# A change to a kernel

A Trainium2 kernel in raw Bass for eight cores. Each change is traced through the code before it is run; then its result is given, and at the end why.

## The inputs

From the reference program:

~~~python
D_MODEL = 1024
BATCH = 8
SEQ = 2048
DEPTH = 1
DEC_BATCH = 128
DEC_SEQ = 8
S5_WIDTH = D_MODEL // 2
S5_GROUP = 16
S5_GROUPS = S5_WIDTH // S5_GROUP
S5_STATE = 64
GM_WIDTH = D_MODEL // 2
GM_HEADS = 8
GM_HEAD_DIM = GM_WIDTH // GM_HEADS
CHUNK = 128
D_FF = ((8 * D_MODEL // 3 + 127) // 128) * 128
CONV_W = 3
IN_COLS = S5_WIDTH + 2 * GM_WIDTH + 2 * D_MODEL
EPS = 1e-6
def setup_inputs(seed: int = 0) -> dict:
    key = jax.random.key(seed)
    ks = jax.random.split(key, 40)
    f32 = jnp.float32
    def nrm(k, shape, scale):
        return jax.random.normal(k, shape, f32) * scale
    n_idx = jnp.arange(S5_STATE, dtype=f32)
    return {
        'x_prompt': nrm(ks[0], (BATCH, SEQ, D_MODEL), 1.0),
        'x_sample': nrm(ks[1], (DEC_BATCH, DEC_SEQ, D_MODEL), 1.0),
        'c_prompt': nrm(ks[2], (BATCH, D_MODEL), 1.0),
        'c_sample': nrm(ks[3], (DEC_BATCH, D_MODEL), 1.0),
        'state_ssm_re': nrm(ks[4], (DEPTH, DEC_BATCH, S5_GROUPS, S5_STATE), 0.5),
        'state_ssm_im': nrm(ks[5], (DEPTH, DEC_BATCH, S5_GROUPS, S5_STATE), 0.5),
        'state_ffn_conv': nrm(ks[6], (DEPTH, DEC_BATCH, CONV_W - 1, 2 * D_FF), 1.0),
        'norm1_g': 1.0 + nrm(ks[7], (DEPTH, D_MODEL), 0.02),
        'norm2_g': 1.0 + nrm(ks[8], (DEPTH, D_MODEL), 0.02),
        'w_ada': nrm(ks[9], (DEPTH, D_MODEL, 6 * D_MODEL), 0.3 * D_MODEL ** -0.5),
        'b_ada': nrm(ks[10], (DEPTH, 6 * D_MODEL), 0.02),
        'w_in': nrm(ks[11], (DEPTH, D_MODEL, IN_COLS), D_MODEL ** -0.5),
        's5_a_re': -0.5 + nrm(ks[12], (DEPTH, S5_GROUPS, S5_STATE), 0.01),
        's5_a_im': jnp.pi * n_idx + nrm(ks[13], (DEPTH, S5_GROUPS, S5_STATE), 0.01),
        's5_log_dt': jax.random.uniform(ks[14], (DEPTH, S5_GROUPS), f32, math.log(1e-3), math.log(1e-1)),
        's5_b_re': nrm(ks[15], (DEPTH, S5_GROUPS, S5_STATE, S5_GROUP), (2.0 * S5_GROUP) ** -0.5),
        's5_b_im': nrm(ks[16], (DEPTH, S5_GROUPS, S5_STATE, S5_GROUP), (2.0 * S5_GROUP) ** -0.5),
        's5_c_re': nrm(ks[17], (DEPTH, S5_GROUPS, S5_GROUP, S5_STATE), (2.0 * S5_STATE) ** -0.5),
        's5_c_im': nrm(ks[18], (DEPTH, S5_GROUPS, S5_GROUP, S5_STATE), (2.0 * S5_STATE) ** -0.5),
        's5_d': nrm(ks[19], (DEPTH, S5_GROUPS, S5_GROUP), 0.5),
        'w_s5_glu': nrm(ks[20], (DEPTH, S5_WIDTH, 2 * D_MODEL), S5_WIDTH ** -0.5),
        'b_s5_glu': nrm(ks[21], (DEPTH, 2 * D_MODEL), 0.02),
        'gm_ln_g': 1.0 + nrm(ks[22], (DEPTH, GM_WIDTH), 0.02),
        'gm_ln_b': nrm(ks[23], (DEPTH, GM_WIDTH), 0.02),
        'gm_w_sp': nrm(ks[24], (DEPTH, GM_HEADS, CHUNK, CHUNK), CHUNK ** -0.5),
        'gm_b_sp': 1.0 + nrm(ks[25], (DEPTH, GM_HEADS, CHUNK), 0.02),
        'w_gm_out': nrm(ks[26], (DEPTH, GM_WIDTH, D_MODEL), GM_WIDTH ** -0.5),
        'w_out': nrm(ks[27], (DEPTH, D_MODEL, D_MODEL), D_MODEL ** -0.5),
        'w_up': nrm(ks[28], (DEPTH, D_MODEL, 2 * D_FF), D_MODEL ** -0.5),
        'w_conv': nrm(ks[29], (DEPTH, CONV_W, 2 * D_FF), CONV_W ** -0.5),
        'b_conv': nrm(ks[30], (DEPTH, 2 * D_FF), 0.02),
        'w_down': nrm(ks[31], (DEPTH, D_FF, D_MODEL), D_FF ** -0.5),
        'final_g': 1.0 + nrm(ks[32], (D_MODEL,), 0.02),
    }
~~~

## The kernel

This version passes the check below. Parts that the changes do not touch are left out, as marked.

~~~python
import contextlib
import math
import numpy as np
import concourse.bass as bass
import concourse.mybir as mybir
from concourse.bass_utils import run_bass_kernel_spmd
F32 = mybir.dt.float32
BF16 = mybir.dt.bfloat16
I32 = mybir.dt.int32
AF = mybir.ActivationFunctionType
ALU = mybir.AluOpType
NCORES = 8
D = 1024
T = 2176
NT = 17
# ... lines 16 to 19 left out
TBS = [(0, 512), (512, 512), (1024, 512), (1536, 512), (2048, 128)]
# ... lines 21 to 27 left out
    def sem(self, name):
        s = self.nc.alloc_semaphore(name=name)
        self.used.append(s)
        return s
# ... lines 32 to 37 left out
def stage_front(nc, K):
    pb, pp, ident, hT, uT = K.pb, K.pp, K.ident, K.hT, K.uT
    with contextlib.ExitStack() as ph:
        def mk(name, shape, dt=F32):
            return ph.enter_context(nc.sbuf_tensor(name, list(shape), dt))
        spare = {"h": [K.hT[:].rearrange("p k t -> p (k t)").bitcast(F32), 0], "y": [K.gy5T[:].rearrange("p a b c -> p (a b c)").bitcast(F32), 0],
                 "p": [K.pastT[:].rearrange("p a b c -> p (a b c)"), 0]}
        def lend(home, rows, cols):
            ap, at = spare[home]
            spare[home][1] = at + cols
            return ap[0:rows, at:at + cols]
# ... lines 49 to 61 stand in the diff
        wcn = lend("h", 44, 512).rearrange("p (a b) -> p a b", a=4); bgn = lend("h", 16, 128)
        acol = mk("acol", [128, 3, 16]); dcol = mk("dcol", [128, 4])
        Bre = lend("p", 128, 256).rearrange("p (a b) -> p a b", a=16); Bim = lend("p", 128, 256).rearrange("p (a b) -> p a b", a=16)
        CTr = mk("CTr", [128, 16, 16]); CTi = mk("CTi", [128, 16, 16]); nCTi = mk("nCTi", [128, 16, 16])
# ... lines 66 to 68 left out
        APr = mk("APr", [128, 9, 16]); APi = mk("APi", [128, 9, 16])
        nr = mk("s5nr", [128, 16]); den = mk("s5den", [128, 16]); t16 = mk("s5t16", [128, 16])
        cr = mk("s5cr", [128, 16]); ci = mk("s5ci", [128, 16])
        bbr = lend("p", 128, 256).rearrange("p (a b) -> p a b", a=16); bbi = lend("h", 128, 256).rearrange("p (a b) -> p a b", a=16)
        WP = [lend("y", 128, 2048).rearrange("p (s r a b c) -> p s r a b c", s=2, r=2, a=16, b=2) for i in range(2)]
# ... lines 74 to 89 stand in the diff
        s_c, s_mb = K.sem("p_c_in"), K.sem("p_mod_bias_in")
        s_an, s_C, s_B, s_col = K.sem("p_s5_rows_in"), K.sem("p_C_in"), K.sem("p_B_in"), K.sem("p_columns_in")
        s_wad = [K.sem("p_wada_slot%d" % i) for i in range(2)]
        s_wU = K.sem("p_wU_in")
        s_io, s_zero = K.sem("p_iota"), K.sem("p_zeroed")
        s_v = K.sem("p_dve_step")
        s_id, s_ld = K.sem("p_ident"), K.sem("p_log_dt_rows")
        s_silu, s_acol, s_CT, s_cT, s_wc = K.sem("p_silu"), K.sem("p_s5_columns"), K.sem("p_C_turned"), K.sem("p_cT"), K.sem("p_columns")
        s_dt, s_mag, s_exp = K.sem("p_dt"), K.sem("p_exp_argument"), K.sem("p_exp")
# ... lines 99 to 116 stand in the diff
            return ap.unsqueeze(1).to_broadcast([128, 2, 16, 16])
        def p2(AP, j0):
            return AP[:, j0:j0 + 2, :].unsqueeze(3).to_broadcast([128, 2, 16, 16])
        with nc.Block() as block:
            @block.sync
            def _(e):
# ... lines 123 to 130 left out
                for gi in range(2):
                    sl = slice(gi * 64, (gi + 1) * 64)
                    e.dma_start(out=Bre[sl], in_=K.bre.rearrange("(pr gi) p h -> gi p pr h", gi=2)[gi]).then_inc(s_B, 16)
                    e.dma_start(out=Bim[sl], in_=K.bim.rearrange("(pr gi) p h -> gi p pr h", gi=2)[gi]).then_inc(s_B, 16)
                e.dma_start(out=bada, in_=K.bada.rearrange("(o n) -> o n", o=1)[:, 0:2048].to_broadcast([17, 2048])).then_inc(s_mb, 16)
                e.dma_start(out=g1r, in_=K.g1.rearrange("(o n) -> o n", o=1).to_broadcast([17, D])).then_inc(s_mb, 16)
                for t in range(NX):
                    e.dma_start(out=xt[t][:], in_=K.x[t * 128:(t + 1) * 128, :]).then_inc(s_x[t], 16)
                for k in range(3):
# ... lines 140 to 158 stand in the diff
                    if j >= 2:
                        e.wait_ge(s_mps, j - 1)
                    e.dma_start(out=wad[j % 2][:], in_=cw(K.wada[:, j * 512:(j + 1) * 512])).then_inc(s_wad[j % 2], 16)
                e.iota(io_i, [[1, 128]], base=0, channel_multiplier=-1).then_inc(s_io, 1)
                load_ada(0)
                load_ada(1)
# ... lines 165 to 218 stand in the diff
                e.wait_ge(s_ld, 1)
                for k in range(3):
                    e.transpose(pb[0][:, k * 16:(k + 1) * 16], an[:, k, :, :].rearrange("p a b -> p (a b)"), ident[0:16, 0:16])
                e.transpose(pb[0][:, 48:52], dn, ident[0:4, 0:4]).then_inc(s_tps, 1)
# ... lines 223 to 225 left out
                ins.then_inc(s_tps, 1)
                e.wait_ge(s_C, 64)
                for ri in range(2):
# ... lines 229 to 238 stand in the diff
                    if j >= 2:
                        e.wait_ge(s_mrow, j - 1)
                    for k in range(8):
                        ins = e.matmul(pb[j % 2][0:17, :], K.cT[:, k, :], wad[j % 2][:, k, :], start=(k == 0), stop=(k == 7))
                    ins.then_inc(s_mps, 1)
                def la_kc(sg):
                    e.wait_ge(s_wp, sg + 1)
                    for jj in range(2):
                        i = 2 * sg + jj
                        if i >= 2:
                            e.wait_ge(s_la, i - 1)
                        for q in range(4):
                            for ri in range(2):
                                ins = e.transpose(pp[2 + i % 2][:, (2 * q + ri) * 128:(2 * q + ri + 1) * 128],
                                                  WP[sg % 2][:, jj, ri, 4 * q:4 * q + 4, :, :].rearrange("p a b c -> p (a b c)"), ident[:])
                        ins.then_inc(s_lps, 1)
                        if i >= 2:
                            e.wait_ge(s_kc, i - 1)
                        for q in range(4):
                            for ri in range(2):
                                ins = e.matmul(pb[2 + i % 2][:, q * 128:(q + 1) * 128], WP[sg % 2][:, jj, ri, 4 * q:4 * q + 4, :, :].rearrange("p a b c -> p (a b c)"),
                                               CP[:, ri, 4 * q:4 * q + 4, :, :].rearrange("p a b c -> p (a b c)"), start=(ri == 0), stop=(ri == 1))
                        ins.then_inc(s_kps, 1)
                e.wait_ge(s_acol, 2)
# ... lines 263 to 300 stand in the diff
                e.activation(ct, ct, AF.Silu).then_inc(s_silu, 1)
                e.wait_ge(s_tps, 1)
                e.copy(acol[:], pb[0][:, 0:48].rearrange("p (a b) -> p a b", b=16)).then_inc(s_acol, 1)
                e.copy(dcol[:], pb[0][:, 48:52]).then_inc(s_acol, 1)
# ... lines 305 to 316 left out
                for gi in range(2):
                    sl = halves[gi]
                    e.copy(CTr[sl], src[0][gi]).then_inc(s_CT, 1)
                    e.copy(CTi[sl], src[1][gi]).then_inc(s_CT, 1)
                    e.activation(nCTi[sl], src[1][gi], AF.Identity, scale=-1.0).then_inc(s_CT, 1)
                e.wait_ge(s_zero, 1)
                for gi in range(2):
# ... lines 324 to 367 stand in the diff
                def tt(out, a, b, op):
                    nonlocal n
                    if n:
                        e.wait_ge(s_v, n)
                    e.tensor_tensor(out, a, b, op).then_inc(s_v, 1)
                    n += 1
                def ts(out, a, x, y, op0, op1=None):
                    nonlocal n
                    if n:
                        e.wait_ge(s_v, n)
                    if op1 is None:
                        e.tensor_scalar(out, a, x, None, op0).then_inc(s_v, 1)
                    else:
                        e.tensor_scalar(out, a, x, y, op0, op1).then_inc(s_v, 1)
                    n += 1
# ... lines 383 to 388 left out
                def frac(a, b, ii, last=None):
                    cp(ii, a)
                    cp(b, ii)
                    tt(a, a, b, ALU.subtract)
                    ts(b, a, 0.0, 1.0, ALU.is_lt, ALU.mult)
                    if last is None:
                        tt(a, a, b, ALU.add)
                    else:
                        e.wait_ge(s_v, n)
                        e.tensor_tensor(a, a, b, ALU.add).then_inc(last, 1)
                def cmul(o_re, o_im, a_re, a_im, b_re, b_im, shape):
                    m = int(np.prod(shape))
                    v1 = c1[:, 0:m]; v2 = c2[:, 0:m]
                    if len(shape) == 2:
                        v1 = v1.rearrange("p (a b) -> p a b", b=shape[1]); v2 = v2.rearrange("p (a b) -> p a b", b=shape[1])
# ... lines 404 to 409 left out
                def bck(ap16, m):
                    return ap16.unsqueeze(1).to_broadcast([128, m, 16])
                def mod_row(j):
# ... lines 413 to 424 stand in the diff
                    j0 = 6 - 2 * sg
                    e.wait_ge(s_v, n)
                    if sg:
                        e.wait_ge(s_wp, sg)
# ... lines 429 to 433 left out
                    for ri, op in ((0, ALU.subtract), (1, ALU.add)):
                        e.wait_ge(s_v, n - 2 + 2 * ri if ri == 0 else n)
                        for gi in range(2):
# ... lines 437 to 441 left out
                            else:
                                ins.then_inc(s_wp, 1)
                def kc(i):
                    tau = i_pow(i)
                    bank = pb[2 + i % 2][:].rearrange("p (q c) -> p q c", q=4)
                    m16 = bm16.unsqueeze(1).to_broadcast([128, 4, 128])
                    e.wait_ge(s_kps, i + 1)
# ... lines 449 to 467 stand in the diff
                tt(th[:], aim, dt[:], ALU.mult)
# ... lines 469 to 474 stand in the diff
                cp(ix[:], ix_i[:])
                tt(den[:], are, are, ALU.mult)
# ... lines 477 to 479 left out
                e.reciprocal(den[:], den[:]).then_inc(s_v, 1)
# ... lines 481 to 486 left out
                tt(APr[:, 1, :], mag[:], cs, ALU.mult)
                tt(APi[:, 1, :], mag[:], sn, ALU.mult)
# ... lines 489 to 496 stand in the diff
                tt(cr[:], nr[:], are, ALU.mult)
                tt(t16[:], APi[:, 1, :], aim, ALU.mult)
# ... lines 499 to 501 left out
                tt(t16[:], nr[:], aim, ALU.mult)
                tt(ci[:], ci[:], t16[:], ALU.subtract)
# ... lines 504 to 555 stand in the diff
    pb, ident, uT, gy5T, fin_p = K.pb, K.ident, K.uT, K.gy5T, K.fin_p
    with contextlib.ExitStack() as ph:
        def mk(name, shape, dt=F32):
            return ph.enter_context(nc.sbuf_tensor(name, list(shape), dt))
        LA, LC, KC, small = K.LA, K.LC, K.KC, K.small
        wad = [mk("wadB%d" % i, [128, 8, 512], BF16) for i in range(2)]
        bada = [mk("badaB%d" % i, [17, 512]) for i in range(2)]
        g2r = gy5T[0:17, 3, :, :].rearrange("p c s -> p (c s)").bitcast(F32)[:, 0:D]
        mrow = [mk("mrowB%d" % i, [17, 512]) for i in range(2)]
# ... lines 565 to 582 left out
        s_mps, s_mev, s_mst, s_mrow = K.sem("s_mod_psum"), K.sem("s_mod_evict"), K.sem("s_mod_step"), K.sem("s_mod_row")
# ... lines 584 to 592 left out
        s_v = [K.sem("s_dve_pair%d" % i) for i in range(2)]
# ... lines 594 to 664 left out
                def mod(j):
                    e.wait_ge(s_wad[j % 2], 16 * (j // 2 + 1))
                    if j:
                        e.wait_ge(s_mev, j)
                    for k in range(8):
                        ins = e.matmul(pb[6][0:17, :], K.cT[:, k, :], wad[j % 2][:, k, :], start=(k == 0), stop=(k == 7))
                    ins.then_inc(s_mps, 1)
# ... lines 672 to 823 left out
    pb, ident, hT, ygT = K.pb, K.ident, K.hT, K.ygT
    with contextlib.ExitStack() as ph:
        def mk(name, shape, dt=F32):
            return ph.enter_context(nc.sbuf_tensor(name, list(shape), dt))
# ... lines 828 to 846 left out
        s_ups = K.sem("g_u_psum"); s_u = K.sem("g_u")
# ... lines 848 to 850 left out
        s_mps = K.sem("g_mix_psum"); s_mix = K.sem("g_mix"); s_yg = K.sem("g_yg")
# ... lines 852 to 1016 left out
    pb, hT, ygT, gy5Tf, mergedT, bgl = K.pb, K.hT, K.ygT, K.gy5Tf, K.mergedT, K.bgl
    with contextlib.ExitStack() as ph:
        def mk(name, shape, dt=F32):
            return ph.enter_context(nc.sbuf_tensor(name, list(shape), dt))
# ... lines 1021 to 1105 left out
    pb, pp, mergedT, hT = K.pb, K.pp, K.mergedT, K.hT
    with contextlib.ExitStack() as ph:
        def mk(name, shape, dt=F32):
            return ph.enter_context(nc.sbuf_tensor(name, list(shape), dt))
        NX = 4
        wo = mk("wo", [128, 8, D], BF16)
        gate = [mk("gm_bc%d" % i, [128, D]) for i in range(2)]
        sh = [mk("sh2_bc%d" % i, [128, D]) for i in range(2)]
        gs = [mk("gs2_bc%d" % i, [128, D]) for i in range(2)]
        xt = [mk("xtB%d" % i, [128, D]) for i in range(NX)]
        yg = [mk("yg%d" % i, [128, D]) for i in range(2)]
        xg = mk("xg", [128, D])
        hr = [mk("hrB%d" % i, [128, D], BF16) for i in range(2)]
        eps = mk("eps_b", [128, 1])
        s_w = [K.sem("o_w_half%d" % i) for i in range(2)]
        s_bc = K.sem("o_mod_bc_in")
        s_x = [K.sem("o_x_slot%d" % i) for i in range(NX)]
        s_st = [K.sem("o_store_slot%d" % i) for i in range(NX)]
        s_v = K.sem("o_dve_step")
        s_ps, s_gx, s_x1 = K.sem("o_psum"), K.sem("o_gated"), K.sem("o_x1")
        s_sq, s_sd, s_rc = K.sem("b_sumsq"), K.sem("b_std"), K.sem("b_rstd")
        s_gn, s_h, s_tr, s_ev = K.sem("b_gained"), K.sem("b_rows"), K.sem("b_turned"), K.sem("b_hT")
        def ss(t):
            return K.rs_all[:, NT + t:NT + t + 1]
# ... lines 1130 to 1223 left out
NA, NB, NS = 1024, 1020, 136
def stage_ffn(nc, K):
    pp, ident, h2T, wc, bcv, past = K.pp, K.ident, K.hT, K.wc, K.bcv, K.pastT
    with contextlib.ExitStack() as ph:
        def mk(name, shape, dt=F32):
            return ph.enter_context(nc.sbuf_tensor(name, list(shape), dt))
# ... lines 1230 to 1241 left out
        eps = mk("eps", [128, 1])
        gf = [mk("gf_bc%d" % i, [128, D]) for i in range(2)]
        fg = mk("fg_bc", [128, D])
        s_bc = K.sem("f_gates_in")
# ... lines 1246 to 1260 left out
        s_sq, s_sd, s_rc, s_y = K.sem("f_sumsq"), K.sem("f_std"), K.sem("f_rstd"), K.sem("f_y")
# ... lines 1262 to 1561 left out
def build_program():
# ... lines 1563 to 1569 left out
    with contextlib.ExitStack() as st:
        K = Kern(nc, st)
        K.x = din("x", [T, D])
        K.c = din("c", [17, D])
        K.sre = din("sre", [16, 2048])
        K.sim = din("sim", [16, 2048])
        K.scv = din("scv", [32, 2 * DFF])
        K.g1 = din("norm1_g", [D])
        K.g2 = din("norm2_g", [D])
        K.wada = din("w_ada", [D, 6 * D])
        K.bada = din("b_ada", [6 * D])
        K.win = din("w_in", [D, 3584])
        K.are = din("s5_a_re", [32, 64])
        K.aim = din("s5_a_im", [32, 64])
        K.ldt = din("s5_log_dt", [32])
        K.bre = din("s5_b_re", [32, 64, 16])
        K.bim = din("s5_b_im", [32, 64, 16])
        K.cre = din("s5_c_re", [32, 16, 64])
        K.cim = din("s5_c_im", [32, 16, 64])
        K.sd = din("s5_d", [32, 16])
        K.wglu = din("w_s5_glu", [512, 2048])
        K.bglu = din("b_s5_glu", [2048])
        K.lng = din("gm_ln_g", [512])
        K.lnb = din("gm_ln_b", [512])
        K.wsp = din("gm_w_sp", [8, 128, 128])
        K.bsp = din("gm_b_sp", [8, 128])
        K.wgo = din("w_gm_out", [512, D])
        K.wout = din("w_out", [D, D])
        K.wup = din("w_up", [D, 2 * DFF])
        K.wcv = din("w_conv", [3, 2 * DFF])
        K.bcvd = din("b_conv", [2 * DFF])
        K.wdn = din("w_down", [DFF, D])
        K.fg = din("final_g", [D])
        K.y = dout("y", [T, D])
        K.pre = dout("p_re", [32, 64])
        K.pim = dout("p_im", [32, 64])
        K.pcv = dout("p_conv", [2, 2 * DFF])
        K.sreo = dout("s_re", [16, 2048])
        K.simo = dout("s_im", [16, 2048])
        K.scvo = dout("s_conv", [32, 2 * DFF])
        K.sv = dout("s_v", [128, 512])
        K.x1d = scratch("x1_scratch", [T, D])
        K.scr_tab = scratch("scr_tab", [128, 2, 16, 256])
        K.modrow = scratch("mod_rows", [17, 6 * D])
        K.pp = [st.enter_context(nc.psum_tensor("pp%d" % i, [128, 1024], F32)) for i in range(4)]
        K.pb = [K.pp[i // 2][:, (i % 2) * 512:(i % 2 + 1) * 512] for i in range(8)]
        K.ident = K.sb("ident", [128, 128])
        K.identb = K.sb("identb", [128, 128], BF16)
        K.pastT = K.sb("pastT", [128, 44, 17, 2])
        K.wc = K.sb("wc", [128, 44, 3])
        K.bcv = K.sb("bcv", [128, 44])
        K.bgl = K.sb("bgl", [128, 16])
        K.rs_all = K.sb("rs_all", [128, 4 * NT])
        K.junk = K.sb("junk", [128, D], BF16)
        K.hT = K.sb("hT", [128, 8, T], BF16)
        with contextlib.ExitStack() as mix:
            def mk(name, shape, dt=F32):
                return mix.enter_context(nc.sbuf_tensor(name, list(shape), dt))
# ... lines 1628 to 1668 left out
        sl = slice(16 * i, 16 * i + 16)
# ... lines 1670 to 1690 left out
    s_v = np.concatenate([r[i]["s_v"].reshape(16, 8, 512) for i in range(NCORES)], axis=0)[None]
    outs = (y_p, y_s, p_re, p_im, p_cv, s_re, s_im, s_cv, s_v)
    return tuple(np.ascontiguousarray(o, dtype=np.float32) for o in outs)
~~~

## The check

Each version is built for the chip and then run in the instruction-level simulator with its race detector on. The run must end, and the outputs must be finite and agree with the reference within bounds. A version can fail by a data race, a semaphore race, a deadlock, NaN or inf, wrong values, a read of memory that it has not written, or a refusal by the build. The simulator fills memory that was never written with NaN and refuses most reads of bytes that still belong to an earlier tile.

## Change 1, to the kernel above

~~~diff
--- before.py
+++ after.py
@@ -49,13 +49,12 @@
         ct = lend("h", 17, D)
         wad = [mk("wad%d" % i, [128, 8, 512], BF16) for i in range(2)]
         bada = lend("h", 17, 2048); g1r = lend("h", 17, D)
-        mrow = [lend("h", 17, 512) for i in range(2)]
-        gs = [mk("gs_bc%d" % i, [128, D]) for i in range(2)]
-        sh = [mk("sh_bc%d" % i, [128, D]) for i in range(2)]
-        wU = mk("wU", [128, 8, 512], BF16)
-        NX = 3
+        mrow = [lend("h", 17, 512) for i in range(4)]
+        modT = mk("modT", [128, 16, 17])
+        wU = wad[0]
+        NX = 8
         xt = [mk("xt%d" % i, [128, D]) for i in range(NX)]
-        hr = [mk("hr%d" % i, [128, D], BF16) for i in range(2)]
+        dg = [mk("dg%d" % i, [128, 128]) for i in range(NX)]
         eps = mk("eps_a", [128, 1]); nhalf = mk("nhalf", [128, 1])
         an = lend("h", 16, 384).rearrange("p (a b c) -> p a b c", a=3, b=2); ldn = lend("h", 16, 2); dn = lend("h", 4, 128)
         Cn = [lend("h", 128, 512).rearrange("p (a b c) -> p a b c", a=4, b=2) for i in range(2)]
@@ -74,16 +73,15 @@
         CP = mk("CP", [128, 2, 16, 2, 16])
         wvt = mk("wvt", [128, 2048])
         wv = [wvt[:, i * 512:(i + 1) * 512].rearrange("p (s a b) -> p s a b", s=2, a=16) for i in range(4)]
-        tp1 = mk("tp1", [128, 1024])
-        lv = [tp1[:, i * 512:(i + 1) * 512].rearrange("p (s a b) -> p s a b", s=2, a=16) for i in range(2)]
-        bm16 = lend("h", 128, 128); ktmp = lend("h", 128, 512).rearrange("p (a b) -> p a b", a=4)
-        ti1, ti2, io_i = (lend("h", 128, 128).bitcast(I32) for i in range(3))
+        smt = [wvt[:, i * 512:(i + 1) * 512].rearrange("p (k n j) -> p k n j", k=4, j=8) for i in range(2)]
+        bm16 = mk("bm16", [128, 128])[:]; ktmp = mk("ktmp", [128, 4, 128])
+        ti1, ti2, io_i = (mk("s5ti%d" % i, [128, 128], I32)[:] for i in range(3))
         ix_i = mk("ix_i", [128, 16], I32); ix = mk("ix", [128, 16])
         ph2 = mk("ph2", [128, 2, 16]); phB = mk("phB", [128, 16]); phI = mk("phI", [128, 16], I32)
-        F = mk("F", [128, 2, 2, 16, 16]); FB = wvt[:, 0:1024]
+        F = mk("F", [128, 3, 16, 16]); FB = wvt[:, 0:768]
         E = [mk("E%d" % i, [128, 1024]) for i in range(2)]
-        FI = E[0][:].bitcast(I32)
-        Ff = F[:].rearrange("p a b c d -> p (a b c d)")
+        FI = E[0][:, 0:768].bitcast(I32)
+        Ff = F[:].rearrange("p a b c -> p (a b c)")
         are, aim = acol[:, 0, :], acol[:, 1, :]
         sn, cs = ang[:, 0, :], ang[:, 1, :]
         R8 = K.small[:, 0, :]
@@ -99,18 +97,15 @@
         s_ang, s_sin = K.sem("p_angle"), K.sem("p_sin")
         s_tps = K.sem("p_turned_psum")
         s_mps, s_mrow = K.sem("p_mod_psum"), K.sem("p_mod_row")
-        s_rowo = [K.sem("p_mod_row_out%d" % i) for i in range(2)]
-        s_bc = K.sem("p_mod_bc_in")
-        s_pw = K.sem("p_powers")
+        s_rtp, s_modT = K.sem("p_mod_turned"), K.sem("p_modT")
         s_wp, s_lps, s_kps, s_la, s_kc = K.sem("p_WP"), K.sem("p_LA_psum"), K.sem("p_KC_psum"), K.sem("p_LA"), K.sem("p_KC")
-        s_lc = K.sem("p_LC_step")
-        s_fa, s_fs = K.sem("p_factor_angle"), K.sem("p_factor_sin")
-        s_tb = K.sem("p_table_step")
-        s_tbo = [K.sem("p_table_out%d" % i) for i in range(2)]
+        s_fa = K.sem("p_factor_angle")
+        s_ta, s_ts = K.sem("p_table_angle"), K.sem("p_table_sin")
+        s_to = [K.sem("p_table_out%d" % i) for i in range(2)]
         s_x = [K.sem("a_x_slot%d" % i) for i in range(NX)]
-        s_sq, s_sd, s_rc = K.sem("a_sumsq"), K.sem("a_std"), K.sem("a_rstd")
-        s_gn, s_h, s_tr, s_ev = K.sem("a_gained"), K.sem("a_rows"), K.sem("a_turned"), K.sem("a_hT")
-        s_ups, s_ua, s_ud = K.sem("u_psum"), K.sem("u_evict_act"), K.sem("u_evict_dve")
+        s_sq, s_sd, s_rc, s_dg = K.sem("a_sumsq"), K.sem("a_std"), K.sem("a_rstd"), K.sem("a_diag")
+        s_tr, s_eva, s_evd, s_smp = K.sem("a_turned"), K.sem("a_hT_act"), K.sem("a_hT_dve"), K.sem("a_sample_gained")
+        s_ups, s_ua = K.sem("u_psum"), K.sem("u_evict")
         def ss(t):
             return K.rs_all[:, t:t + 1]
         def w2(ap):
@@ -140,19 +135,19 @@
                     e.dma_start(out=wcn[:, k, :], in_=K.wcv[k].rearrange("(c p) -> c p", p=128)).then_inc(s_col, 16)
                 e.dma_start(out=wcn[:, 3, :], in_=K.bcvd.rearrange("(c p) -> c p", p=128)).then_inc(s_col, 16)
                 e.dma_start(out=bgn, in_=K.bglu.rearrange("(c p) -> c p", p=128)).then_inc(s_col, 16)
-                for j in range(4):
-                    e.wait_ge(s_mrow, j + 1)
-                    e.dma_start(out=K.modrow[:, j * 512:(j + 1) * 512], in_=mrow[j % 2]).then_inc(s_rowo[j % 2], 16)
-                    if j % 2:
-                        e.wait_ge(s_rowo[0], 8 * (j + 1))
-                        e.wait_ge(s_rowo[1], 8 * (j + 1))
-                        dst = sh if j == 1 else gs
-                        c0 = (j // 2) * D
-                        e.dma_start(out=dst[0][:], in_=K.modrow[0:1, c0:c0 + D].to_broadcast([128, D])).then_inc(s_bc, 16)
-                        e.dma_start(out=dst[1][:], in_=K.modrow[1:17, c0:c0 + D].unsqueeze(1).to_broadcast([16, 8, D])).then_inc(s_bc, 16)
+                def table_out(qq):
+                    for ti in range(2):
+                        e.wait_ge(s_ts, 2 * qq + ti + 1)
+                        e.dma_start(out=K.scr_tab[:, ti, qq * 4:(qq + 1) * 4, :], in_=E[ti][:].rearrange("p (a c) -> p a c", c=256)).then_inc(s_to[ti], 16)
                 for t in range(NX, NT):
-                    e.wait_ge(s_h, t - NX + 1)
+                    e.wait_ge(s_tr, 8 * ((t - NX) // 4 + 1))
                     e.dma_start(out=xt[t % NX][:], in_=K.x[t * 128:(t + 1) * 128, :]).then_inc(s_x[t % NX], 16)
+                    if t == 11 or t == 15:
+                        table_out(t // 4 - 2)
+                table_out(2)
+                table_out(3)
+                e.wait_ge(s_to[0], 64)
+                e.wait_ge(s_to[1], 64)
             @block.gpsimd
             def _(e):
                 def load_ada(j):
@@ -165,54 +160,10 @@
                 e.iota(ti1, [[1, 8], [0, 16]], base=0, channel_multiplier=0).then_inc(s_io, 1)
                 e.iota(ti2, [[0, 128]], base=0, channel_multiplier=1).then_inc(s_io, 1)
                 e.iota(ix_i[:], [[1, 16]], base=0, channel_multiplier=0).then_inc(s_io, 1)
-                e.memset(CP[:], 0.0).then_inc(s_zero, 1)
-                e.memset(WP[0], 0.0).then_inc(s_zero, 1)
-                e.memset(WP[1], 0.0).then_inc(s_zero, 1)
-                e.memset(K.LC[:], 0.0).then_inc(s_zero, 1)
                 load_ada(2)
                 load_ada(3)
+                e.wait_ge(s_mps, 3)
                 e.dma_start(out=wU[:], in_=cw(K.win[:, 0:512])).then_inc(s_wU, 16)
-                e.wait_ge(s_zero, 4)
-                e.wait_ge(s_pw, 1)
-                e.wait_ge(s_CT, 6)
-                n = 0
-                for jg in range(4):
-                    for ri in range(2):
-                        x_, y_ = (CTr, CTi) if ri == 0 else (nCTi, CTr)
-                        if n:
-                            e.wait_ge(s_lc, n)
-                        e.tensor_tensor(lv[0], p2(APr, 2 * jg + 1), w2(x_[:]), ALU.mult).then_inc(s_lc, 1)
-                        e.tensor_tensor(lv[1], p2(APi, 2 * jg + 1), w2(y_[:]), ALU.mult).then_inc(s_lc, 1)
-                        n += 2
-                        e.wait_ge(s_lc, n)
-                        for gi in range(2):
-                            sl = slice(gi * 64, (gi + 1) * 64)
-                            e.tensor_tensor(K.LC[sl, 2 * jg:2 * jg + 2, ri, :, gi * 16:(gi + 1) * 16], lv[0][sl], lv[1][sl], ALU.subtract).then_inc(s_lc, 1)
-                            n += 1
-                e.wait_ge(s_fs, 1)
-                e.wait_ge(s_lc, n)
-                m = 0
-                v1 = tp1[:].rearrange("p (a b c) -> p a b c", b=16, c=16)
-                for qq in range(4):
-                    q4 = slice(4 * qq, 4 * qq + 4)
-                    S1, C1 = (F[:, i, 0, q4, :].unsqueeze(2).to_broadcast([128, 4, 16, 16]) for i in range(2))
-                    S16, C16 = (F[:, i, 1, q4, :].unsqueeze(3).to_broadcast([128, 4, 16, 16]) for i in range(2))
-                    for ti, (a0, b0, a1, b1, op) in enumerate(((S16, C1, C16, S1, ALU.add), (C16, C1, S16, S1, ALU.subtract))):
-                        if m:
-                            e.wait_ge(s_tb, m)
-                        if qq:
-                            e.wait_ge(s_tbo[ti], 16 * qq)
-                        v0 = E[ti][:].rearrange("p (a b c) -> p a b c", b=16, c=16)
-                        e.tensor_tensor(v0, a0, b0, ALU.mult).then_inc(s_tb, 1)
-                        e.tensor_tensor(v1, a1, b1, ALU.mult).then_inc(s_tb, 1)
-                        m += 2
-                        e.wait_ge(s_tb, m)
-                        e.tensor_tensor(E[ti][:], E[ti][:], tp1[:], op).then_inc(s_tb, 1)
-                        m += 1
-                        e.wait_ge(s_tb, m)
-                        e.dma_start(out=K.scr_tab[:, ti, qq * 4:(qq + 1) * 4, :], in_=E[ti][:].rearrange("p (a c) -> p a c", c=256)).then_inc(s_tbo[ti], 16)
-                e.wait_ge(s_tbo[0], 64)
-                e.wait_ge(s_tbo[1], 64)
             @block.tensor
             def _(e):
                 e.wait_ge(s_id, 1)
@@ -229,10 +180,6 @@
                     for b in range(4):
                         ins = e.transpose(pb[2 + ri][:, b * 128:(b + 1) * 128], Cn[ri][:, b, :, :].rearrange("p a b -> p (a b)"), ident[:])
                 ins.then_inc(s_tps, 1)
-                e.wait_ge(s_col, 80)
-                for k in range(4):
-                    e.transpose(pb[4][:, k * 44:(k + 1) * 44], wcn[:, k, :], ident[0:44, 0:44])
-                e.transpose(pb[4][:, 176:192], bgn, ident[0:16, 0:16]).then_inc(s_tps, 1)
                 e.wait_ge(s_cT, 1)
                 def mod(j):
                     e.wait_ge(s_wad[j % 2], 16 * (j // 2 + 1))
@@ -263,38 +210,68 @@
                 mod(0)
                 mod(1)
                 e.wait_ge(s_CT, 10)
-                e.wait_ge(s_wc, 3)
                 la_kc(0)
+                la_kc(1)
                 mod(2)
-                la_kc(1)
-                mod(3)
                 la_kc(2)
                 la_kc(3)
-                for step in range(NT + 2):
-                    t = step
-                    if t < NT:
-                        e.wait_ge(s_h, t + 1)
-                        if t >= 2:
-                            e.wait_ge(s_ev, t - 1)
-                        else:
-                            e.wait_ge(s_mrow, 4)
+                mod(3)
+                e.wait_ge(s_mrow, 4)
+                for i in range(16):
+                    ins = e.transpose(pb[0][:, i * 17:(i + 1) * 17], mrow[i // 4][:, (i % 4) * 128:(i % 4 + 1) * 128], ident[0:17, 0:17])
+                ins.then_inc(s_rtp, 1)
+                e.wait_ge(s_col, 80)
+                for k in range(4):
+                    e.transpose(pb[1][:, k * 44:(k + 1) * 44], wcn[:, k, :], ident[0:44, 0:44])
+                e.transpose(pb[1][:, 176:192], bgn, ident[0:16, 0:16]).then_inc(s_rtp, 1)
+                def turn(b):
+                    for k in range(8):
+                        g = 8 * b + k
+                        if b == 0 and k == 0:
+                            e.wait_ge(s_modT, 1)
+                        if b == 0 and k == 1:
+                            e.wait_ge(s_wc, 3)
+                        if b == 0 and k == 2:
+                            e.wait_ge(s_kc, 12)
+                        if g >= 4:
+                            e.wait_ge(s_eva if g % 2 == 0 else s_evd, (g - 4) // 2 + 1)
+                        for tt in range(4):
+                            t = 4 * b + tt
+                            if k == 0:
+                                e.wait_ge(s_dg, t + 1)
+                            ins = e.matmul(pb[g % 4][:, tt * 128:(tt + 1) * 128], xt[t % NX][:, k * 128:(k + 1) * 128], dg[t % NX][:], start=True, stop=True)
+                        ins.then_inc(s_tr, 1)
+                def turn_sample():
+                    e.wait_ge(s_dg, 17)
+                    e.wait_ge(s_eva, 16)
+                    e.wait_ge(s_evd, 16)
+                    for k in range(8):
+                        ins = e.matmul(pb[k // 4][:, (k % 4) * 128:(k % 4 + 1) * 128], xt[0][:, k * 128:(k + 1) * 128], dg[0][:], start=True, stop=True)
+                        if k % 4 == 3:
+                            ins.then_inc(s_tr, 1)
+                def proj(b):
+                    t0, tn = TBS[b]
+                    if b < 4:
+                        e.wait_ge(s_eva, 4 * b + 4)
+                        e.wait_ge(s_evd, 4 * b + 4)
+                    else:
+                        e.wait_ge(s_smp, 4)
+                    if b == 0:
+                        e.wait_ge(s_wU, 16)
+                        e.wait_ge(s_la, 8)
+                    for q in range(4):
+                        if b:
+                            e.wait_ge(s_ua, 4 * (b - 1) + q + 1)
                         for k in range(8):
-                            ins = e.transpose(pb[t % 2].bitcast(BF16)[:, k * 128:(k + 1) * 128], hr[t % 2][:, k * 128:(k + 1) * 128], K.identb[:])
-                        ins.then_inc(s_tr, 1)
-                    t = step - 1
-                    if t >= 0 and (t % 4 == 3 or t == 16):
-                        b = t // 4
-                        t0, tn = TBS[b]
-                        e.wait_ge(s_ev, t + 1)
-                        if b == 0:
-                            e.wait_ge(s_wU, 16)
-                            e.wait_ge(s_la, 8)
-                        for q in range(4):
-                            if b:
-                                e.wait_ge(s_ua if q % 2 == 0 else s_ud, 2 * (b - 1) + q // 2 + 1)
-                            for k in range(8):
-                                ins = e.matmul(pb[4 + q][:, 0:tn], wU[:, k, q * 128:(q + 1) * 128], hT[:, k, t0:t0 + tn], start=(k == 0), stop=(k == 7))
-                            ins.then_inc(s_ups, 1)
+                            ins = e.matmul(pb[4 + q][:, 0:tn], wU[:, k, q * 128:(q + 1) * 128], hT[:, k, t0:t0 + tn], start=(k == 0), stop=(k == 7))
+                        ins.then_inc(s_ups, 1)
+                turn(0)
+                for b in range(1, 4):
+                    turn(b)
+                    proj(b - 1)
+                turn_sample()
+                proj(3)
+                proj(4)
             @block.scalar
             def _(e):
                 e.wait_ge(s_c, 16)
@@ -324,44 +301,65 @@
                     sl = halves[gi]
                     e.copy(CP[sl, 0, :, gi, :], src[0][gi]).then_inc(s_CT, 1)
                     e.activation(CP[sl, 1, :, gi, :], src[1][gi], AF.Identity, scale=-1.0).then_inc(s_CT, 1)
-                e.wait_ge(s_tps, 4)
-                e.copy(K.wc[:], pb[4][:, 0:132].rearrange("p (k c) -> p c k", c=44)).then_inc(s_wc, 1)
-                e.copy(K.bcv[:], pb[4][:, 132:176]).then_inc(s_wc, 1)
-                e.copy(K.bgl[:], pb[4][:, 176:192]).then_inc(s_wc, 1)
                 def square(t):
                     e.wait_ge(s_x[t % NX], 16 * (t // NX + 1))
                     if t:
                         e.wait_ge(s_sq, t)
                     e.activation(K.junk[:], xt[t % NX][:], AF.Square, accum_out=ss(t)).then_inc(s_sq, 1)
+                def root(t):
+                    e.wait_ge(s_sq, t + 1)
+                    e.activation(ss(t), ss(t), AF.Sqrt, scale=1.0 / D, bias=eps[:, 0:1]).then_inc(s_sd, 1)
                 def la(i):
                     e.wait_ge(s_lps, i + 1)
                     e.copy(K.LA[:, :, 7 - i_pow(i), :, :], pp[2 + i % 2][:].rearrange("p (q r c) -> p q r c", q=4, r=2)).then_inc(s_la, 1)
-                for t in range(NX):
+                def table(qq):
+                    for ti in range(2):
+                        e.wait_ge(s_ta, 2 * qq + ti + 1)
+                        e.activation(E[ti][:], E[ti][:], AF.Sin, scale=-6.28318, bias=nhalf[:, 0:1]).then_inc(s_ts, 1)
+                def evict(b):
+                    for k in range(0, 8, 2):
+                        g = 8 * b + k
+                        e.wait_ge(s_tr, g + 1)
+                        if g == 0:
+                            e.wait_ge(s_modT, 1)
+                        e.activation(hT[:, k, b * 512:(b + 1) * 512], pb[g % 4], AF.Identity, bias=modT[:, k, 0:1], scale=modT[:, 8 + k, 0:1]).then_inc(s_eva, 1)
+                def u_evict(b):
+                    t0, tn = TBS[b]
+                    for q in range(4):
+                        e.wait_ge(s_ups, 4 * b + q + 1)
+                        e.copy(uT[:, q, :, t0 // 8:(t0 + tn) // 8], pb[4 + q][:, 0:tn].rearrange("p (c s) -> p s c", s=8)).then_inc(s_ua, 1)
+                for t in range(4):
                     square(t)
                 for i in range(4):
                     la(i)
-                e.wait_ge(s_fa, 1)
-                e.activation(Ff, Ff, AF.Sin, scale=6.28318, bias=nhalf[:, 0:1]).then_inc(s_fs, 1)
+                table(0)
+                for t in range(4, 6):
+                    square(t)
                 for i in range(4, 8):
                     la(i)
-                for step in range(NT + 5):
-                    t = step
-                    if t < NT:
-                        if t >= NX:
+                for t in range(6, 8):
+                    square(t)
+                for t in range(8):
+                    root(t)
+                e.wait_ge(s_rtp, 1)
+                e.copy(modT[:], pb[0][:, 0:272].rearrange("p (a b) -> p a b", b=17)).then_inc(s_modT, 1)
+                e.wait_ge(s_rtp, 2)
+                e.copy(K.wc[:], pb[1][:, 0:132].rearrange("p (k c) -> p c k", c=44)).then_inc(s_wc, 1)
+                e.copy(K.bcv[:], pb[1][:, 132:176]).then_inc(s_wc, 1)
+                e.copy(K.bgl[:], pb[1][:, 176:192]).then_inc(s_wc, 1)
+                evict(0)
+                for b in range(1, 4):
+                    if b > 1:
+                        for t in range(4 * b, 4 * b + 4):
                             square(t)
-                        e.wait_ge(s_sq, t + 1)
-                        e.activation(ss(t), ss(t), AF.Sqrt, scale=1.0 / D, bias=eps[:, 0:1]).then_inc(s_sd, 1)
-                    t = step - 2
-                    if 0 <= t < NT:
-                        e.wait_ge(s_tr, t + 1)
-                        e.copy(hT[:, :, t * 128:(t + 1) * 128], pb[t % 2].bitcast(BF16).rearrange("p (k c) -> p k c", c=128)).then_inc(s_ev, 1)
-                    t = step - 4
-                    if t >= 0 and (t % 4 == 3 or t == 16):
-                        b = t // 4
-                        t0, tn = TBS[b]
-                        for q in (0, 2):
-                            e.wait_ge(s_ups, 4 * b + q + 1)
-                            e.copy(uT[:, q, :, t0 // 8:(t0 + tn) // 8], pb[4 + q][:, 0:tn].rearrange("p (c s) -> p s c", s=8)).then_inc(s_ua, 1)
+                            root(t)
+                    evict(b)
+                    u_evict(b - 1)
+                    table(b)
+                square(16)
+                root(16)
+                u_evict(3)
+                u_evict(4)
             @block.vector
             def _(e):
                 n = 0
@@ -413,12 +411,11 @@
                     e.wait_ge(s_mps, j + 1)
                     sl = slice(j * 512, (j + 1) * 512)
                     if j < 2:
-                        e.tensor_tensor(mrow[j % 2], pb[j % 2][0:17, :], bada[:, sl], ALU.add).then_inc(s_mrow, 1)
+                        e.tensor_tensor(mrow[j], pb[j % 2][0:17, :], bada[:, sl], ALU.add).then_inc(s_mrow, 1)
                         return
-                    e.wait_ge(s_rowo[j % 2], 16)
-                    tt(mrow[j % 2], pb[j % 2][0:17, :], bada[:, sl], ALU.add)
+                    tt(mrow[j], pb[j % 2][0:17, :], bada[:, sl], ALU.add)
                     e.wait_ge(s_v, n)
-                    e.scalar_tensor_tensor(mrow[j % 2], mrow[j % 2], 1.0, g1r[:, (j - 2) * 512:(j - 1) * 512], ALU.add, ALU.mult).then_inc(s_mrow, 1)
+                    e.scalar_tensor_tensor(mrow[j], mrow[j], 1.0, g1r[:, (j - 2) * 512:(j - 1) * 512], ALU.add, ALU.mult).then_inc(s_mrow, 1)
                 def wp_group(sg):
                     nonlocal n
                     W = WP[sg % 2]
@@ -449,19 +446,58 @@
                     if tau:
                         e.tensor_tensor(K.KC[:, :, tau, :], bank, m16, ALU.mult).then_inc(s_kc, 1)
                         return
-                    e.tensor_tensor(ktmp, bank, m16, ALU.mult).then_inc(s_kc, 1)
+                    e.tensor_tensor(ktmp[:], bank, m16, ALU.mult).then_inc(s_kc, 1)
                     e.wait_ge(s_kc, i + 1)
                     for q in range(4):
                         e.scalar_tensor_tensor(K.KC[:, q, 0, :], ident[:], dcol[:, q:q + 1], ktmp[:, q, :], ALU.mult, ALU.add).then_inc(s_kc, 1)
+                def lc_group(jg):
+                    nonlocal n
+                    e.wait_ge(s_v, n)
+                    for i, (A_, C_) in enumerate(((APr, CTr), (APi, CTi), (APr, nCTi), (APi, CTr))):
+                        e.tensor_tensor(wv[i], p2(A_, 2 * jg + 1), w2(C_[:]), ALU.mult).then_inc(s_v, 1)
+                    n += 4
+                    for ri in range(2):
+                        e.wait_ge(s_v, n - 2 + 2 * ri if ri == 0 else n)
+                        for gi in range(2):
+                            sl = slice(gi * 64, (gi + 1) * 64)
+                            e.tensor_tensor(K.LC[sl, 2 * jg:2 * jg + 2, ri, :, gi * 16:(gi + 1) * 16], wv[2 * ri][sl], wv[2 * ri + 1][sl], ALU.subtract).then_inc(s_v, 1)
+                            n += 1
+                def table_angle(qq):
+                    f16 = F[:, 0, 4 * qq:4 * qq + 4, :].unsqueeze(3).to_broadcast([128, 4, 16, 16])
+                    for ti in range(2):
+                        f1 = F[:, 1 + ti, 4 * qq:4 * qq + 4, :].unsqueeze(2).to_broadcast([128, 4, 16, 16])
+                        if qq:
+                            e.wait_ge(s_to[ti], 16 * qq)
+                        tt(E[ti][:].rearrange("p (a b c) -> p a b c", b=16, c=16), f16, f1, ALU.add)
+                    for ti in range(2):
+                        e.wait_ge(s_v, n - 1 + ti)
+                        e.scalar_tensor_tensor(E[ti][:], E[ti][:], 1.0, E[ti][:], ALU.is_ge, ALU.subtract).then_inc(s_ta, 1)
+                def diag(t):
+                    e.wait_ge(s_sd, t + 1)
+                    e.reciprocal(ss(t), ss(t)).then_inc(s_rc, 1)
+                    if t >= NX:
+                        e.wait_ge(s_tr, 8 * ((t - NX) // 4 + 1))
+                    e.wait_ge(s_rc, t + 1)
+                    e.tensor_scalar(dg[t % NX][:], ident[:], ss(t), None, ALU.mult).then_inc(s_dg, 1)
+                def evict(b):
+                    for k in range(1, 8, 2):
+                        g = 8 * b + k
+                        e.wait_ge(s_tr, g + 1)
+                        if g == 1:
+                            e.wait_ge(s_modT, 1)
+                        e.tensor_scalar(hT[:, k, b * 512:(b + 1) * 512], pb[g % 4], modT[:, 8 + k, 0:1], modT[:, k, 0:1], ALU.mult, ALU.add).then_inc(s_evd, 1)
                 e.wait_ge(s_io, 1)
                 e.tensor_single_scalar(ident[:], io_i, 0, ALU.is_equal).then_inc(s_id, 1)
-                e.wait_ge(s_an, 64)
-                e.tensor_copy(an[:, 2, :, :], ldn.unsqueeze(2).to_broadcast([16, 2, 64])).then_inc(s_ld, 1)
                 e.memset(eps[:], EPS).then_inc(s_v, 1)
                 e.memset(nhalf[:], -3.14159).then_inc(s_v, 1)
                 n = 2
+                e.memset(CP[:], 0.0).then_inc(s_zero, 1)
+                e.wait_ge(s_an, 64)
+                e.tensor_copy(an[:, 2, :, :], ldn.unsqueeze(2).to_broadcast([16, 2, 64])).then_inc(s_ld, 1)
                 e.wait_ge(s_id, 1)
                 cp(K.identb[:], ident[:])
+                e.memset(WP[0], 0.0).then_inc(s_zero, 1)
+                e.memset(WP[1], 0.0).then_inc(s_zero, 1)
                 e.wait_ge(s_dt, 1)
                 e.tensor_tensor(mag[:], are, dt[:], ALU.mult).then_inc(s_mag, 1)
                 e.tensor_tensor(R8, are, dt[:], ALU.mult).then_inc(s_mag, 1)
@@ -469,6 +505,8 @@
                 ts(ang[:, 0, :], th[:], 1.0 / TWO_PI, 0.5, ALU.mult, ALU.add)
                 ts(ang[:, 1, :], th[:], 1.0 / TWO_PI, 0.75, ALU.mult, ALU.add)
                 frac(ang[:], angB, angI.bitcast(I32), s_ang)
+                e.memset(K.LC[:], 0.0).then_inc(s_v, 1)
+                n += 1
                 e.wait_ge(s_io, 4)
                 ts(ti2, ti2, 4, None, ALU.arith_shift_right)
                 tt(bm16, ti1, ti2, ALU.is_equal)
@@ -489,8 +527,7 @@
                 cmul(APr[:, 2, :], APi[:, 2, :], APr[:, 1, :], APi[:, 1, :], APr[:, 1, :], APi[:, 1, :], [16])
                 cmul(APr[:, 3:5, :], APi[:, 3:5, :], APr[:, 1:3, :], APi[:, 1:3, :], bck(APr[:, 2, :], 2), bck(APi[:, 2, :], 2), [2, 16])
                 cmul(APr[:, 5:9, :], APi[:, 5:9, :], APr[:, 1:5, :], APi[:, 1:5, :], bck(APr[:, 4, :], 4), bck(APi[:, 4, :], 4), [4, 16])
-                e.wait_ge(s_v, n)
-                e.tensor_scalar(K.small[:, 1, :], APi[:, 8, :], -1.0, None, ALU.mult).then_inc(s_pw, 1)
+                ts(K.small[:, 1, :], APi[:, 8, :], -1.0, None, ALU.mult)
                 cp(K.small[:, 2, :], APr[:, 8, :])
                 cp(K.small[:, 3, :], APi[:, 8, :])
                 ts(nr[:], APr[:, 1, :], -1.0, None, ALU.add)
@@ -504,52 +541,63 @@
                 tt(ci[:], ci[:], den[:], ALU.mult)
                 e.wait_ge(s_B, 64)
                 cmul(bbr, bbi, cr[:].unsqueeze(2).to_broadcast([128, 16, 16]), ci[:].unsqueeze(2).to_broadcast([128, 16, 16]), Bre, Bim, [16, 16])
-                e.wait_ge(s_mb, 32)
                 e.wait_ge(s_zero, 3)
                 wp_group(0)
-                mod_row(0)
                 wp_group(1)
-                mod_row(1)
-                kc(0)
-                kc(1)
+                e.wait_ge(s_wp, 2)
                 ts(ph2[:, 0, :], th[:], 8.0 / TWO_PI, None, ALU.mult)
                 frac(ph2[:, 0, :], phB[:], phI[:])
                 ts(ph2[:, 1, :], ph2[:, 0, :], 16.0, None, ALU.mult)
                 frac(ph2[:, 1, :], phB[:], phI[:])
-                tt(FB[:, 0:512].rearrange("p (w a b) -> p w a b", w=2, b=16), ph2[:].unsqueeze(3).to_broadcast([128, 2, 16, 16]),
-                   ix[:].unsqueeze(1).unsqueeze(1).to_broadcast([128, 2, 16, 16]), ALU.mult)
-                ts(Ff[:, 0:512], FB[:, 0:512], 0.5, None, ALU.add)
-                ts(Ff[:, 512:1024], FB[:, 0:512], 0.75, None, ALU.add)
-                frac(Ff, FB, FI, s_fa)
-                mod_row(2)
-                wp_group(2)
+                ixb = ix[:].unsqueeze(1).to_broadcast([128, 16, 16])
+                tt(F[:, 0], ph2[:, 1, :].unsqueeze(2).to_broadcast([128, 16, 16]), ixb, ALU.mult)
+                tt(F[:, 1], ph2[:, 0, :].unsqueeze(2).to_broadcast([128, 16, 16]), ixb, ALU.mult)
+                ts(F[:, 2], F[:, 1], 0.75, None, ALU.add)
+                ts(F[:, 1], F[:, 1], 0.5, None, ALU.add)
+                frac(Ff, FB, FI)
+                kc(0)
+                kc(1)
+                e.wait_ge(s_mb, 32)
+                mod_row(0)
+                mod_row(1)
                 kc(2)
                 kc(3)
-                mod_row(3)
+                wp_group(2)
                 wp_group(3)
+                table_angle(0)
+                mod_row(2)
                 for i in range(4, 8):
                     kc(i)
-                for step in range(NT + 5):
-                    t = step
-                    if t < NT:
-                        sm = int(t == 16)
-                        e.wait_ge(s_sd, t + 1)
-                        e.reciprocal(ss(t), ss(t)).then_inc(s_rc, 1)
-                        e.wait_ge(s_rc, t + 1)
-                        if t == 0:
-                            e.wait_ge(s_bc, 64)
-                        e.scalar_tensor_tensor(xt[t % NX][:], xt[t % NX][:], ss(t), gs[sm][:], ALU.mult, ALU.mult).then_inc(s_gn, 1)
-                        e.wait_ge(s_gn, t + 1)
-                        if t >= 2:
-                            e.wait_ge(s_tr, t - 1)
-                        e.tensor_tensor(hr[t % 2][:], xt[t % NX][:], sh[sm][:], ALU.add).then_inc(s_h, 1)
-                    t = step - 4
-                    if t >= 0 and (t % 4 == 3 or t == 16):
-                        b = t // 4
-                        t0, tn = TBS[b]
-                        for q in (1, 3):
-                            e.wait_ge(s_ups, 4 * b + q + 1)
-                            e.tensor_copy(uT[:, q, :, t0 // 8:(t0 + tn) // 8], pb[4 + q][:, 0:tn].rearrange("p (c s) -> p s c", s=8)).then_inc(s_ud, 1)
+                lc_group(0)
+                for t in range(4):
+                    diag(t)
+                mod_row(3)
+                for t in range(4, 8):
+                    diag(t)
+                lc_group(1)
+                evict(0)
+                table_angle(1)
+                evict(1)
+                for t in range(8, 12):
+                    diag(t)
+                lc_group(2)
+                evict(2)
+                table_angle(2)
+                for t in range(12, 16):
+                    diag(t)
+                evict(3)
+                diag(16)
+                lc_group(3)
+                e.wait_ge(s_v, n)
+                for h in range(2):
+                    e.wait_ge(s_tr, 33 + h)
+                    gs_ = modT[:, 8 + 4 * h:12 + 4 * h, 1:17].unsqueeze(3).to_broadcast([128, 4, 16, 8])
+                    e.tensor_tensor(smt[h], pb[h].rearrange("p (k n j) -> p k n j", k=4, j=8), gs_, ALU.mult).then_inc(s_smp, 1)
+                for h in range(2):
+                    e.wait_ge(s_smp, h + 1)
+                    sh_ = modT[:, 4 * h:4 * h + 4, 1:17].unsqueeze(3).to_broadcast([128, 4, 16, 8])
+                    e.tensor_tensor(hT[:, 4 * h:4 * h + 4, 2048:T].rearrange("p k (n j) -> p k n j", j=8), smt[h], sh_, ALU.add).then_inc(s_smp, 1)
+                table_angle(3)
 def i_pow(i):
     return 6 - 2 * (i // 2) + i % 2
 def stage_s5(nc, K):
~~~

### Trace

1. Hunks in order.
 - Allocation: `mrow` becomes four lent slots; `modT` [128,16,17] is new; `wU = wad[0]`; `NX = 8`; `dg` x8 replaces `hr`; `smt` views `wvt`; `bm16`, `ktmp`, `ti1`, `ti2`, `io_i` leave the "h" home; `F` becomes [128,3,16,16].
 - Semaphores: `s_rowo`, `s_bc`, `s_pw`, `s_lc`, `s_fs`, `s_tb`, `s_tbo`, `s_ud`, `s_gn`, `s_h`, `s_ev` go; `s_rtp`, `s_modT`, `s_ta`, `s_ts`, `s_to`, `s_dg`, `s_eva`, `s_evd`, `s_smp` come.
 - sync: table stores and x reloads. gpsimd: memsets, LC and the table leave; `wU` waits `s_mps` 3.
 - tensor: `turn`, `turn_sample`, `proj`. scalar: `table`, `evict`, `u_evict`. vector: `lc_group`, `table_angle`, `diag`, `evict`, sample path.

2. Does `wU = wad[0]` overwrite weights in use? Slot 0 holds j=0, then j=2. The load waits `s_mps` 3, which is mod(2) complete; mod(3) reads `wad[1]`. Projection 0 waits `s_wU` 16. The `load_ada(2)` write is ordered through `s_wad[0]` 32 before mod(2). This closes.

3. Which "h" bytes are alive when `evict(0)` writes `hT`? The home `hT` is 8*2176 bf16 = 34816 bytes per partition, 8704 fp32 columns. The printed lends are ct 1024, bada 2048, g1r 1024, mrow 4*512 = 2048, an 384, ldn 2, dn 128, Cn 1024, wcn 512, bgn 128, bbi 256: 8578, with any in the unprinted lines unknown. The old list had mrow 1024 plus bm16 128, ktmp 512 and three 128s = 1024, so 2048 as well. The sum is the old one exactly, and fits.

 Readers before `evict(0)`: mrow transposes end at `s_rtp` 1, wcn and bgn at 2. Scalar evict(0) waits `s_rtp` 2 by program order. Vector evict(0) waits `s_tr` 2; tensor issues turn after those transposes and matmuls complete in order. `mod_row` reads of bada and g1r are done by `s_mrow` 4. `bbi` is read by `wp_group` on vector, completed through `s_wp` 4, which the tensor passed in la_kc(3). All closed.

4. Does `evict` on scalar, at even k, race with wcn DMA writes? They were awaited by `s_col` 80. Closed.

5. PSUM banks. mod uses pb[0], pb[1]. la_kc uses pp[2], pp[3] (pb 4–7) and pb[2], pb[3]. mod(2) into pb[0] waits `s_mrow` 1; mod(3) waits 2. Transposes of `mrow` into pb[0] wait `s_mrow` 4. wcn goes to pb[1] after that. turn: g=0 into pb[0] waits `s_modT` 1; g=1 into pb[1] waits `s_wc` 3; g=2, 3 into pb[2], pb[3] waits `s_kc` 12. kc(0) adds 1+4 only if tau is 0. `i_pow`: i=0 gives 6, i=6 gives 0, i=7 gives 1. At i=6, the wait `s_kc` i+1 = 7 is exact, then four more: 11, and i=7 makes 12. Closed. la_kc i=7 waits `s_kc` 6; fine.

 g>=4: g=4 waits `s_eva` 1 (g=0 evicted); g=5 waits `s_evd` 1; g=31 waits `s_evd` 14, which is g=27. The bank is g%4, so each is right. turn_sample waits 16 and 16, pb[0] and pb[1].

6. proj into pb[4..7]: b=0 waits `s_la` 8; later b waits `s_ua` 4(b-1)+q+1. `s_eva` 4b+4 and `s_evd` 4b+4 cover eight k. For b=4, `s_smp` 4. Each is one bank per fp32 512. Closed.

7. Is the fp32 transform right? turn computes `xt_k.T @ dg`, giving x[t,d]*rstd[t] at [d,t]. Stationary and moving are both fp32, exact operands in dtype. evict: scale `modT[:, 8+k, 0:1]`, bias `modT[:, k]`. mrow 0,1 hold shift (columns 0–1023), mrow 2,3 hold (1+scale)*g; transposes i 0..7 shift, 8..15 gain. Column 0 is the prompt, 1..16 the samples, 8 tokens each, n-major as the old broadcast had it. Matches.

8. Deadlock in x reloads and diag. sync t=8 waits `s_tr` 8, t=12 waits 16, t=16 waits 24. Scalar: evict(0); b=1: evict(1), u_evict(0), table(1). Vector: evict(0), table_angle(1) waits `s_to` 16, which needs `table_out(0)`, issued by sync at t=11 after `s_tr` 8 and `s_ts` 1,2. Good. Then evict(1) needs turn(1), which needs `s_dg` 8, available. turn(2) needs `s_dg` 9..12, after diag(8..11), needing scalar roots, which come at b=2 after table(1), u_evict(0). table(1) waits `s_ta` 4, given before vector evict(1). u_evict(0) needs proj(0), after turn(1). No cycle. Tensor: turn(1), proj(0), turn(2).

 b=2 on vector: evict(2), table_angle(2) waits `s_to` 32, from table_out(1) at t==15 after `s_tr` 16. Scalar: square(8..11), root, evict(2), u_evict(1), table(2) waits `s_ta` 6. Then square(12..15). Vector's diag(12..15) follows table_angle(2). turn(3), proj(2), evict(3). Scalar u_evict(2), table(3) waits `s_ta` 8. On vector, table_angle(3) is last, after diag(16), which waits `s_sd` 17. Scalar root(16) comes after table(3). So scalar waits at table(3) for `s_ta` 7, while vector waits at diag(16) for `s_sd` 17?

9. Recheck that loop: `for b in range(1, 4)`: at b=3, squares 12–15, evict(3), u_evict(2), `table(b)` with b=3, and only then `square(16)`, `root(16)`. `table(3)` executes `e.wait_ge(s_ta, 7)`. `s_ta` gets two per `table_angle`; three calls (0, 1, 2) precede `diag(16)`, so 6. `diag(16)` executes `e.wait_ge(s_sd, 17)`, and `s_sd` stands at 16: roots 0–7, 8–11, 12–15. Vector's `table_angle(3)` stands after diag(16), lc_group(3) and the sample loop. Neither queue can pass its wait, as each engine runs its own stream in order. No other engine increments `s_ta` or `s_sd` in the printed lines.

10. Does anything earlier fail first? LC is zeroed by `e.memset(K.LC[:], 0.0)` on vector with `n += 1`, and the lc writes wait `s_v`. The zero count is CP, WP0, WP1: scalar's `s_zero` 1 is met by CP, since CP's memset is issued first; the three increments come from one in-order queue. `evict` on vector before `table_angle`: E readers wait `s_to`. `wvt` serves FB, WP and LC temporaries; lc_group waits the whole count `n`, while the last `wp_group` final is on `s_wp`. lc_group(0) rewrites `wv` after wp_group(3); its finals read `wv`, and the last needs a wait that covers it. `kc(4..7)` waits `s_kps` 8, which needs tensor past `s_wp` 4. Closed. FB after `wp_group(1)`: `s_wp` 2 is waited. `smt` waits `n`.

 PSUM reads at pb[0] in the sample products come after scalar's evictions, through `s_tr` 33.

11. The forecast: many rewritten accesses close, but the scalar `table(3)` against vector `diag(16)` is a cycle on every schedule. Tensor then waits at `s_dg` 17 in turn_sample, and sync at `s_ts` 7 for table_out(3). The run is expected to hang.

Verdict before the run: it deadlocks (chance of passing: 3 in 100).

### Result

The version deadlocked.

~~~text
DeadlockException: Deadlock detected!
simulate(): machine quiescent with 5 timeline(s) still parked — deadlock:
  Core 0: DVE waits for ACT, ACT waits for DVE.
  Core 0: DVE is stuck at I-1379 (EventSemaphore, just before kernel.py:477): a_std (Sem148) is 16 and must be >= 17. ACT I-937 (Activation, kernel.py:311) would add 1, but comes 8 instructions after I-929, where ACT is stuck.
  Core 0: ACT is stuck at I-929 (EventSemaphore, just before kernel.py:318): p_table_angle (Sem135) is 6 and must be >= 7. DVE I-1411 (TensorScalarPtr, kernel.py:474) would add 1, but comes 32 instructions after I-1379, where DVE is stuck; 1 more instruction would add to it.
  Core 0: PL is stuck at I-1428 (EventSemaphore, just before kernel.py:33): barrier_Pool_Activation_PE_DVE_SP_gather (Sem96) is 0 and must be >= 4. ACT I-1419 (Drain, just after kernel.py:330) would add 1, but comes 26 instructions after I-929, where ACT is stuck; 27 more instructions would add to it.
  Core 0: PE is stuck at I-645 (EventSemaphore, just before kernel.py:249): a_diag (Sem150) is 16 and must be >= 17. DVE I-1383 (TensorScalarPtr, kernel.py:481) would add 1, but comes 4 instructions after I-1379, where DVE is stuck.
  Core 0: SP is stuck at I-104 (EventSemaphore, just before kernel.py:141): p_table_sin (Sem136) is 6 and must be >= 7. ACT I-930 (Activation, kernel.py:318) would add 1, but comes 1 instruction after I-929, where ACT is stuck; 1 more instruction would add to it.
~~~

## Trying a fix

Step 9 found this cycle: DVE at diag(16) needs a_std 17 and holds 16; ACT at table(3) needs p_table_angle 7 and holds 6. ACT must issue root(16) before table(3); that leaves the vector order and its late table_angle(3) intact.

~~~diff
--- before.py
+++ after.py
@@ -356,7 +356,9 @@
                     evict(b)
                     u_evict(b - 1)
-                    table(b)
+                    if b < 3:
+                        table(b)
                 square(16)
                 root(16)
+                table(3)
                 u_evict(3)
                 u_evict(4)
~~~

Root(16) now needs only the last x load, which sync issues after s_tr 24 and table_out(1). Diag(16), turn_sample and the sample products then precede table_angle(3), which needs s_to 48 from table_out(2). Projection 4 waits for u_evict(3), but nothing before table(3) needs projection 4. All counts keep their totals. The sample path and last table quarter now run for the first time, so a race or wrong value there remains the main risk. Chance of passing: 86 in 100.

The patched version passed the check.

The run confirms that the cycle is gone and that the sample path and last table quarter hold in the simulator; the patched version was not run on a chip. It cures the fault: every wait stays, only ACT's issue order changes, and `u_evict(3)` still follows `table(3)`. "ACT must issue root(16) before table(3)" is too strong: `table_angle(3)` ahead of `diag(16)` would break the cycle too. The printed lines show no second such place.

## Why change 1 failed

Two in-order queues must not each hold, behind the wait at which they stand, the increment that the other awaits. Before the change gpsimd multiplied the table out of the factor sines, and the scalar queue's only part in it was taking those sines, ahead of the loop of roots.

The rule comes from the code and the message; the Trainium skill's architecture page adds that each engine has its own instruction stream and meets the others only through semaphores. A chip would hang as well (not run).

The trace in hindsight. The forecast was right, by the real cause. Step 8 raised the cycle and step 9 decided it.

Step 6 holds. Step 10's closing over `wv` holds too: `kc(4..7)` runs before `lc_group(0)`, and its wait for `s_kps` 8 needs the tensor queue past `s_wp` 4. One phrase of step 10, "E readers wait `s_to`", is turned round: `s_to` counts the stores that read `E`, and `table_angle`, which rewrites `E`, waits for it. The ordering it meant is there.

Step 3's sum counts the printed lends only, as it says. The patched version's pass settles, for the simulator, the doubts over `hT` aliasing, banks and `smt`.

To carry over. When work is interleaved across two in-order queues in a loop, check the last trip and the odd tail item: list each queue's waits in order and confirm that no wait needs an increment that the other queue issues behind a wait for something this queue issues only after its own wait.
